# A change to a kernel

A Trainium2 kernel in Tile. Each change is traced through the code before it is run; then its result is given, and at the end why.

## The inputs

From the reference program:

~~~python
D_MODEL = 1024
BATCH = 1
SEQ = 512
DEPTH = 1
GRID_W = 64
CTX_LEN = 256
CONV_W = 1024
CONV_K = 3
N_HEADS = 16
HEAD_DIM = 64
ATTN_W = N_HEADS * HEAD_DIM
WIN_ROWS_MAX = 8
WIN_COLS = 16
ROPE_BASE = 10000.0
EPS = 1e-6
N_BRANCH = 2
IN_SIZES = [CONV_W] * 4 + [ATTN_W] * 4 + [D_MODEL] * N_BRANCH
IN_COLS = sum(IN_SIZES)
K_OFF = 4 * CONV_W + ATTN_W
V_END = 4 * CONV_W + 3 * ATTN_W
MEM_LEN = 256
N_DIFF_HEADS = 4
DIFF_V_DIM = 2 * HEAD_DIM
N_FOX_HEADS = 8
N_MEM_HEADS = 4
MEM_HEAD_DIM = D_MODEL // N_MEM_HEADS
D_FF = 4 * D_MODEL
N_BUCKETS = 32
MAX_DISTANCE = 128
Q_BLOCK = 128
DIFF_QK_W = N_DIFF_HEADS * 2 * HEAD_DIM
DIFF_V_W = N_DIFF_HEADS * DIFF_V_DIM
FOX_W = N_FOX_HEADS * HEAD_DIM
IN_SPLITS = [DIFF_QK_W, DIFF_QK_W, DIFF_V_W, FOX_W, FOX_W, FOX_W, N_FOX_HEADS, D_MODEL, D_MODEL]
IN_COLS_2 = int(sum(IN_SPLITS))
IN_OFFSETS = [int(v) for v in np.cumsum(IN_SPLITS)[:-1]]
_drawn_inputs = setup_inputs
def setup_inputs(seed=0):
    out = dict(first_inputs(seed))
    for name, value in second_inputs(seed + 1).items():
        if name != "x":
            out[name + "_2"] = value
    return out
def setup_inputs(seed=0):
    import zlib
    import numpy as np
    out = dict(_drawn_inputs(seed))
    spreads = {}
    factors = {'conv_b': 7.726,
     'rpb': 8.0,
     'lambda_q1_2': 8.0,
     'lambda_k1_2': 3.715,
     'lambda_q2_2': 3.159,
     'g_subln_2': 8.0,
     'g_mix_2': 3.924,
     'g_mem_q_2': 8.0,
     'g_mem_kv_2': 8.0,
     'g_mlp_2': 8.862,
     'g_final_2': 8.749}
    for name, (base, spread) in spreads.items():
        noise = np.random.default_rng([zlib.crc32(name.encode()), seed]).standard_normal(out[name].shape)
        drawn = base * np.exp(spread * noise) if base else spread * noise
        out[name] = __import__('jax').numpy.asarray(drawn.astype(out[name].dtype))
    for name, factor in factors.items():
        out[name] = (out[name] * factor).astype(out[name].dtype)
    return out
~~~

## The kernel

This version passes the check below. Parts that the changes do not touch are left out, as marked.

~~~python
import math
from collections import deque
from contextlib import ExitStack, contextmanager
import numpy as np
import concourse.bacc as bacc
import concourse.bass as bass
import concourse.tile as tile
from concourse import mybir
from concourse.bass_utils import run_bass_kernel_spmd
F32 = mybir.dt.float32
F32R = mybir.dt.float32r
AF = mybir.ActivationFunctionType
ALU = mybir.AluOpType
AX = mybir.AxisListType
PSUM = bass.MemoryType.PSUM
NEG = -1.0e30
EPS = 1e-6
SWAP16 = [i ^ 16 for i in range(32)]
C_BMOD, C_PREG, C_CW, C_CB, C_GKV, C_SUB = 0, 24, 32, 56, 64, 72
NCOL = 73
START = 6
LAG = 30
NORM = 24
EARLY = 2
def weight_order():
    o = []
    kv = [("wkvk", i) for i in range(8)] + [("wkvv", i) for i in range(8)]
    for i in range(16):
        o.append(("wmod", i))
        if i >= START:
            o.append(kv.pop(0))
    o += kv
    o += [("wv", i) for i in range(8)]
    for t in range(8):
        o += [("wink", t), ("winq", t)] + ([("winz", t)] if t < 6 else [])
    o += [("winz", 6), ("winz", 7)] + [("wmod", 16 + i) for i in range(8)]
    for t in range(8):
        o += [("winc", t), ("winx", t), ("winza", t), ("winb", t)]
    for t in range(8):
        o += [("wingb", t), ("woa", t), ("winga", t), ("woc", t)]
    o += [("wo", i) for i in range(8)]
    o += [("w2va", i) for i in range(4)] + [("w2vb", i) for i in range(4)]
    for t in range(4):
        o += [("w2qa", t), ("w2ka", t)]
    for t in range(4):
        o += [("w2qb", t), ("w2kb", t)]
    for t in range(EARLY):
        o += [("w2ga", t), ("w2gb", t)]
    for t in range(EARLY):
        o += [("wdf", t)]
    for t in range(EARLY, 8):
        o += [("w2ga", t), ("w2gb", t), ("wdf", t)]
    o += [("wo2", i) for i in range(8)]
    o += [("wqm", i) for i in range(8)]
    o += [("wom", i) for i in range(8)]
    for half in range(2):
        o += [("w1", 16 * half + i) for i in range(16)]
        o += [("w2", 16 * half + i) for i in range(16)]
    return o
class Net:
    def __init__(self, ctx, tc, I, out):
        self.tc, self.nc, self.I, self.out = tc, tc.nc, I, out
        self.stack = ctx
        self.cst = self.pool("cst", 1)
        self.wr = self.pool("wr", 2)
        self.wh = self.pool("wh", 4)
# ... lines 67 to 72 left out
        self.tps = self.pool("tps", 2, space=PSUM)
        self.dr = self.pool("dr", 1, space=bass.MemoryType.DRAM)
        self.order = weight_order()
        self.pos = self.loaded = self.conved = 0
        self.raw, self.conv = {}, {}
        self.gens = deque()
        self.later = []
        self.done = 0
        self.cnt = 0
        self.pn = 4
        self.lo_pool = 0
    def pool(self, name, bufs, **kw):
        return self.stack.enter_context(self.tc.tile_pool(name=name, bufs=bufs, **kw))
    @contextmanager
    def scope(self):
        old = self.stack
        with ExitStack() as st:
            self.stack = st
            yield
        self.stack = old
    def t(self, pool, shape, name, dt=F32R):
        return pool.tile(list(shape), dt, tag=name, name=name)
    def big(self, name):
        return self.px.tile([128, 2, 8, 512], F32R, tag="x", name=name)
    def s(self, name="s", shape=(128, 512), dt=F32):
        return self.psb.tile(list(shape), dt, tag="s", name=name)
    def m(self, shape=(128, 8), name="m", dt=F32):
        return self.pm.tile(list(shape), dt, tag="m", name=name)
    def accp(self):
        return self.acc.tile([128, 512], F32, tag="acc", name="acc")
    def sp(self):
        return self.sps.tile([128, 512], F32, tag="sp", name="sp")
    def tp(self):
        return self.tps.tile([128, 512], F32, tag="tp", name="tp")
    def matmul(self, *args, **kw):
        return self.tc.keep_in_program_order(self.nc.tensor.matmul(*args, **kw))
    def transpose(self, *args):
        return self.tc.keep_in_program_order(self.nc.tensor.transpose(*args))
    def after(self, n, fn):
        self.later.append((self.done + n, fn))
    def pump(self, n=1):
        self.done += n
        due = [e for e in self.later if e[0] <= self.done]
        self.later = [e for e in self.later if e[0] > self.done]
        for _, fn in due:
            fn()
        self.cnt += n
        while self.cnt >= self.pn:
            self.cnt -= self.pn
            self.step()
    def step(self):
        if self.gens:
            try:
                next(self.gens[0])
            except StopIteration:
                self.gens.popleft()
    def flush(self):
        due, self.later = self.later, []
        for _, fn in due:
            fn()
    def drain(self):
        self.flush()
        while self.gens:
            self.step()
    def pipeline(self, items, stages, lags, ready):
        todo, flight, tick = deque(items), [], 0
        while todo or flight:
            idle = True
            if todo and ready(todo[0]):
                flight.append([todo.popleft(), tick, 0])
            for f in list(flight):
                while f[2] < len(stages) and tick - f[1] >= lags[f[2]]:
                    r = stages[f[2]](f[0])
                    f[2] += 1
                    if r is False:
                        continue
                    if r is not None:
                        yield from r
                    idle = False
                    yield
                if f[2] == len(stages):
                    flight.remove(f)
            tick += 1
            if idle:
                yield
    def ahead(self, load, conv):
        n = len(self.order)
        while self.loaded < min(load, n):
            name, i = self.order[self.loaded]
            if self.loaded < 32:
                t = self.t(self.p0, (128, 1024), "f", F32)
            else:
                t = self.t(self.wr, (128, 1024), "wr", F32)
            self.nc.sync.dma_start(t, self.I[name][i])
            self.raw[self.loaded] = t
            self.loaded += 1
        while self.conved < min(conv, n):
            t = self.raw.pop(self.conved)
            h, l = self.t(self.wh, (128, 1024), "wh"), self.t(self.wl, (128, 1024), "wl")
            self.nc.scalar.copy(h, t)
            e = self.nc.gpsimd if self.lo_pool and self.conved % self.lo_pool == 0 else self.nc.vector
            e.tensor_tensor(l, t, h.bitcast(F32), ALU.subtract)
            self.conv[self.conved] = (h, l)
            self.conved += 1
    def get(self, name, i, look=2):
        assert self.order[self.pos] == (name, i), (self.order[self.pos], name, i)
        p = self.pos
        self.ahead(p + 1, p + 1)
        self.ahead(p + 1 + look, p + 1 + look)
        self.ahead(p + (3 if p >= 32 else 5) + look, 0)
        self.pos += 1
        return self.conv.pop(p)
    def mm3(self, ps, wh, wl, xh, xl, first, last):
        mm = self.matmul
        mm(ps, wh, xh, start=first, stop=False)
        mm(ps, wh, xl, start=False, stop=False)
        mm(ps, wl, xh, start=False, stop=last)
        self.pump(3 if xh.shape[-1] > 256 else 1.5)
    def f_mm(self, ps, w, X, n0, n1, k0=0):
        wh, wl = (t.rearrange("p (k f) -> p k f", k=8) for t in w)
        K = len(X)
        for k in range(K):
            self.mm3(ps, wh[:, k0 + k], wl[:, k0 + k], X[k][:, 0, n0:n1], X[k][:, 1, n0:n1], k == 0, k == K - 1)
    def f_unit(self, name, i, X):
        w = self.get(name, i)
        ps = self.accp()
        self.f_mm(ps, w, X, 0, 512)
        return ps
    def f_units_split(self, units, X, evicts):
        ws = [self.get(*u, look=0) for u in units]
        ps = [self.accp() for _ in units]
        for half in range(2):
            n0 = 256 * half
            if half:
                self.flush()
            for u in range(len(units)):
                self.f_mm(ps[u][:, n0 : n0 + 256], ws[u], X, n0, n0 + 256)
        for u in range(len(units)):
            evicts[u](ps[u])
    def t_phase(self, names, L, evict, tail=1):
        n = len(names)
        accs = [self.accp() for _ in range(4)]
        K = 2 * n
        def part(c, w, u):
            wh, wl = (t.rearrange("p (k f) -> p k f", k=2) for t in w)
            mm = self.matmul
            for i in range(2):
                k = 2 * u + i
                xh, xl = (L[k][:, j, 128 * c : 128 * c + 128] for j in range(2))
                mm(accs[c], xh, wh[:, i], start=k == 0, stop=False)
                mm(accs[c], xh, wl[:, i], start=False, stop=False)
                mm(accs[c], xl, wh[:, i], start=False, stop=k == K - 1)
                self.pump(3)
        for u in range(n - tail):
            w = self.get(*names[u])
            for c in range(4):
                part(c, w, u)
        ws = [self.get(*names[u], look=0) for u in range(n - tail, n)]
        for c in range(4):
            if c == 3:
# ... lines 233 to 236 left out
    def rstd(self, ms, n):
        r = self.m((128, 8), "rstd")[:, :n]
        self.nc.gpsimd.tensor_scalar(r, ms, 1.0, EPS, ALU.mult, ALU.add)
        self.nc.gpsimd.tensor_tensor(r, r, self.nhalf[:, :n], ALU.pow)
        return r
    def hilo(self, dh, dl, src, scale=None):
        nc = self.nc
        if scale is None:
            nc.scalar.copy(dh, src)
            nc.vector.tensor_tensor(dl, src, dh.bitcast(F32), ALU.subtract)
        else:
            nc.scalar.activation(dh, src, AF.Copy if isinstance(scale, float) else AF.Identity, scale=scale)
            nc.vector.scalar_tensor_tensor(dl, src, scale, dh.bitcast(F32), ALU.mult, ALU.subtract)
    def transposes(self, ps, src, n):
        for j in range(n):
            self.transpose(ps[:, 128 * j : 128 * j + 128], src[:, 128 * j : 128 * j + 128], self.ident)
    def norm_to_f(self, c, x, gB, X):
# ... lines 254 to 260 left out
        for h in range(2):
            sl = slice(512 * h, 512 * h + 512)
            nc.vector.scalar_tensor_tensor(xn[h], x[:, sl], r, gB[:, sl], ALU.mult, ALU.mult)
        def turn():
            for h in range(2):
                t = self.tp()
                self.transposes(t, xn[h], 4)
                sl = (slice(4 * h, 4 * h + 4), slice(128 * c, 128 * c + 128))
                self.hilo(X[:, 0, sl[0], sl[1]], X[:, 1, sl[0], sl[1]], t.rearrange("p (k n) -> p k n", k=4))
        self.after(NORM, turn)
    def bcast(self, pool, name, n=1024):
        t = self.t(pool, (128, 1024), "gB", F32)
        self.nc.sync.dma_start(t[:, :n], self.I[name].to_broadcast([128, n]))
        return t
# ... lines 275 to 315 left out
        nc, I = self.nc, self.I
        t = lambda shape, name, dt=F32: self.t(self.cst, shape, name, dt)
        self.cond = t([128, 16], "cond")
# ... lines 319 to 339 left out
    def col(self, j):
        return self.colv[:, j : j + 1]
    def phase0(self):
        nc, I = self.nc, self.I
# ... lines 344 to 352 left out
        nc.scalar.activation(cm, self.cond, AF.Tanh, scale=0.5)
# ... lines 354 to 359 left out
        def load_x():
            i = len(xs)
            if i < 6:
                x = f4()
                nc.sync.dma_start(x, I["xp"][i] if i < 4 else I["ctx"][i - 4])
                xs.append(x)
        def scaled(x):
            xn = f4()
            ms = self.m((128, 8), "ms")
            nc.scalar.activation(xn, x, AF.Square, scale=1 / 32, accum_out=ms[:, 0:1])
            r = self.rstd(ms[:, 0:1], 1)
            nc.vector.tensor_scalar(x, x, r, None, ALU.mult)
            return x
        MT = [memT[k // 2][:, k % 2] for k in range(8)]
        msb = []
        st = {}
        def mod_unit(i):
            b, kk = divmod(i, 4)
            wh, wl = (t.rearrange("p (k f) -> p k f", k=2) for t in self.get("wmod", i))
            if kk == 0:
                st["mp"] = self.accp()
            mp = st["mp"]
            for j in range(2):
                k = 2 * kk + j
                self.matmul(mp[0:4, :], self.m4[:, k, 0:4], wh[:, j], start=k == 0, stop=False)
                self.matmul(mp[0:2, :], self.m4[:, k, 0:2], wl[:, j], start=False, stop=k == 7)
            if kk == 3:
                mb = self.s("msb", (4, 512))
                nc.scalar.copy(mb, mp[0:4, :])
                msb.append(mb)
        self.mod_unit, self.msb = mod_unit, msb
        def memk(i):
            ps = self.accp()
            self.f_mm(ps[:, :256], self.get("wkvk", i), MT, 0, 256)
            kf = self.s("kf", (128, 2, 256), F32R)
            self.hilo(kf[:, 0], kf[:, 1], ps[:, :256])
            nc.sync.dma_start(self.km_d[i // 2][:, i % 2], kf.bitcast(F32))
# ... lines 397 to 415 left out
        done = []
        for x in mem:
            scaled(x)
        def mem_turn():
            for c in range(2):
                xn = mem[c]
                for k4 in range(2):
                    t = self.tp()
                    self.transposes(t, xn[:, 512 * k4 : 512 * k4 + 512], 4)
                    for j in range(4):
                        k = 4 * k4 + j
                        T = memT[k // 2]
                        self.hilo(T[:, k % 2, 0, 128 * c : 128 * c + 128], T[:, k % 2, 1, 128 * c : 128 * c + 128],
                                  t[:, 128 * j : 128 * j + 128], self.col(C_GKV + k))
# ... lines 430 to 448 left out
        A = self.t(self.cst, [128, 8, 2], "A", F32)
# ... lines 450 to 454 left out
        for k in range(8):
            for src, e, dst, n in ((done[0:4], 0, self.hT[k], 4), (done[4:6], 1, self.hc[k], 2)):
# ... lines 457 to 460 left out
                N = 128 * n
# ... lines 462 to 468 left out
    def bias_tables(self):
# ... lines 470 to 474 left out
        R = self.s("rpb")[0:16, 0:465].rearrange("h (r j) -> h r j", r=15)
        nc.gpsimd.dma_start(R, self.I["rpb"])
        T = [self.t(self.p1, (16, 4, 31, 8), "f", F32) for _ in range(2)]
# ... lines 478 to 487 left out
    def strips(self, rb, oh):
        nc = self.nc
        ps = self.tp()
        self.matmul(ps[0:4, :], rb, oh, start=True, stop=True)
        f = self.t(self.p1, (4, 640), "f", F32)
        nc.vector.tensor_scalar(f[:, 0:512], ps[0:4, :], -1.0, None, ALU.mult)
        nc.vector.memset(f[:, 512:640], -NEG)
        nc.sync.dma_start(self.strip_d, f.unsqueeze(1).to_broadcast([4, 128, 640]))
# ... lines 496 to 521 left out
    def rope(self, ps, rotate=0):
        nc = self.nc
        u, r, w = self.s("u"), self.s("r"), self.s("w")
        nc.vector.tensor_tensor(u, ps, self.cos, ALU.mult)
        nc.vector.stream_shuffle(r, ps, SWAP16)
        nc.gpsimd.tensor_tensor(r, r, self.sin, ALU.mult)
        n = 512 - rotate
        nc.gpsimd.tensor_tensor(w[:, 0:n], u[:, rotate:512], r[:, rotate:512], ALU.add)
        if rotate:
            nc.gpsimd.tensor_tensor(w[:, n:512], u[:, 0:rotate], r[:, 0:rotate], ALU.add)
        return w
    def stack_q(self, pool, src, scale):
        nc = self.nc
        q = self.t(pool, (128, 2, 512), "q")
        for j in range(2):
            b, o = slice(64 * j, 64 * j + 64), slice(64 - 64 * j, 128 - 64 * j)
            nc.scalar.activation(q[b, j], src[b], AF.Copy, scale=scale)
            nc.vector.scalar_tensor_tensor(q[o, j], src[b], scale, q[b, j].bitcast(F32), ALU.mult, ALU.subtract)
        return q
    def stack_k(self, pool, src, n, name):
        nc = self.nc
        k, l = self.t(pool, (128, 2, n), name), self.t(pool, (128, n), name + "l")
        for j in range(2):
            b, o = slice(64 * j, 64 * j + 64), slice(64 - 64 * j, 128 - 64 * j)
            nc.scalar.copy(k[b, j], src[b])
            nc.scalar.copy(k[o, j], src[b])
            nc.vector.tensor_tensor(l[b], src[b], k[b, j].bitcast(F32), ALU.subtract)
        return k, l
    def scores2(self, s, q, j, cols, kk, kl):
        b = slice(64 * j, 64 * j + 64)
        self.matmul(s, q[:, j, cols], kk, start=True, stop=False)
        self.matmul(s, q[b, j, cols], kl, start=False, stop=True)
    def softmax(self, s, bias, N):
        nc = self.nc
        P = self.s("P")
        mx = self.m((128, 4), "mx")
        nc.vector.tensor_tensor_reduce(P[:, :N], s[:, :N], bias, 1.0, -NEG, ALU.add, ALU.min, mx[:, 0:1])
        nc.scalar.activation(P[:, :N], P[:, :N], AF.Exp, scale=-1.0, bias=mx[:, 0:1], accum_out=mx[:, 1:2])
        nc.vector.reciprocal(mx[:, 2:3], mx[:, 1:2])
        nc.gpsimd.tensor_scalar(P[:, :N], P[:, :N], mx[:, 2:3], 1.0, ALU.mult, ALU.mult)
        return P
    def pv2(self, o, v, PT, cols, blocks, first=False, last=False, parts=(0, 1)):
        for e in parts:
            P = PT[:, e].rearrange("p c i n -> p (c i) n")[:, blocks]
            self.matmul(o[:, cols], v, P, start=first and e == parts[0], stop=last and e == parts[-1])
    def pv_out(self, w, o, j):
        b = slice(64 * j, 64 * j + 64)
        self.nc.scalar.copy(w[b], o[64:128])
        self.nc.vector.tensor_tensor(w[b], o[0:64], w[b], ALU.add)
    def silu2(self, ps):
        z = self.s("z")
        self.nc.scalar.activation(z, ps, AF.Tanh, scale=0.5)
        self.nc.vector.scalar_tensor_tensor(z, z, 1.0, ps, ALU.add, ALU.mult)
        return z
    def phase_attn(self):
        nc = self.nc
        ppt, pp, pc = self.pool("ppt", 2), self.pool("pp", 2), self.pool("pc2", 1)
# ... lines 579 to 584 left out
        st, zs = {}, {}
        items = [dict(t=t, j=j, c=c) for t in range(8) for j in range(2) for c in range(4)]
        def scores(it):
            t, j, c = it["t"], it["j"], it["c"]
            h = 2 * t + j
# ... lines 590 to 599 left out
            else:
                two = lambda x: x.rearrange("p (t n) -> p t n", n=128)[:, 0:4:3]
                self.scores2(s[:, 0:256], q, j, cols, two(kk[:, j]), two(kl[b]))
            self.scores2(s[:, 256:512], q, j, cols, ck[:, j], cl[b])
            it["P"] = self.softmax(s, bias[h % 2][:, c // 3], 512)
        def trans(it):
            h, c = 2 * it["t"] + it["j"], it["c"]
            tp = self.tp()
            self.transposes(tp, it.pop("P"), 4)
            d = [st["PT", h][:, e, c].rearrange("p i n -> p (i n)") for e in range(2)]
            self.hilo(d[0], d[1], tp)
        def pv(it):
            return pv_head(it["t"], it["j"]) if it["c"] == 3 else False
        def pv_head(t, j):
            v = st[t][3]
            PT = st.pop(("PT", 2 * t + j))
            o = self.accp()
            c = lambda a, n=1: slice(128 * a, 128 * (a + n))
            V = lambda kt: v[:, kt, j]
            self.pv2(o, V(4), PT, c(0, 4), slice(2, 16, 4), first=True)
            self.pv2(o, V(1), PT, c(0, 2), slice(1, 5, 3))
            self.pv2(o, V(2), PT, c(1, 2), slice(5, 9, 3))
            yield
            self.pv2(o, V(3), PT, c(2, 2), slice(9, 14, 4))
            self.pv2(o, V(0), PT, c(0), slice(0, 1))
            self.pv2(o, V(0), PT, c(3), slice(12, 13))
            self.pv2(o, V(5), PT, c(0, 4), slice(3, 16, 4), last=True)
            if j == 0:
                st["w", t] = self.s("w")
            self.pv_out(st["w", t], o, j)
            if j == 0:
                return
            while t not in zs:
                yield
            w, z = st.pop(("w", t)), zs.pop(t)
            nc.vector.scalar_tensor_tensor(z[:, 64:512], w[:, 0:448], 0.5, z[:, 64:512], ALU.mult, ALU.mult)
            nc.vector.scalar_tensor_tensor(z[:, 0:64], w[:, 448:512], 0.5, z[:, 0:64], ALU.mult, ALU.mult)
            p = self.t(pc, (128, 2, 512), "pB")
            self.hilo(p[:, 0], p[:, 1], z)
            nc.sync.dma_start(self.pB_d[t], p.bitcast(F32))
            del st[t]
        self.gens.append(self.pipeline(items, [scores, trans, pv], [0, 2, 3], lambda it: it["t"] in st))
        self.pn = 3.7
        self.lo_pool = 0
        for t in range(8):
            v = self.t(pp, (128, 6, 2, 128), "v")
            nc.sync.dma_start(v.bitcast(F32), self.v_d[:, :, 2 * t : 2 * t + 2].rearrange("k p h e -> p k h e"))
            w = self.get("wink", t)
            ps, pk = self.accp(), self.accp()
            self.f_mm(ps, w, self.hT, 0, 512)
            u = self.rope(ps)
            self.f_mm(pk[:, :256], w, self.hc, 0, 256)
# ... lines 652 to 654 left out
            q = self.stack_q(pp, u, -0.125)
            self.after(LAG, lambda t=t, e=(q, k, kc, v): st.__setitem__(t, e))
            if t < 6:
                zs[t] = self.silu2(self.f_unit("winz", t, self.hT))
        for t in (6, 7):
            zs[t] = self.silu2(self.f_unit("winz", t, self.hT))
        for i in range(8):
            self.mod_unit(16 + i)
            self.pump(6)
        for b in range(2):
            ps = self.tp()
            self.matmul(ps, self.sel[0:4, 2:130], self.msb[b][0:4, :], start=True, stop=True)
            sl = slice(512 * b, 512 * b + 512)
            bB, gB = self.s("bB"), self.s("pgB")
            nc.sync.dma_start(bB, self.I["bgt"][:, sl].to_broadcast([128, 512]))
            nc.sync.dma_start(gB, self.I["postg"][:, sl].to_broadcast([128, 512]))
            nc.vector.tensor_tensor(bB, ps, bB, ALU.add)
            nc.vector.tensor_tensor(self.G[:, sl], bB, gB, ALU.mult)
        self.drain()
        self.pn = 4
        self.lo_pool = 0
    def phase_conv(self):
        nc = self.nc
        pab, pu = self.pool("pab", 8), self.pool("pu", 1)
        self.pA, self.pB = ([self.t(pab, (128, 2, 512), n) for _ in range(8)] for n in ("pA", "pB"))
        for t in range(8):
            nc.sync.dma_start(self.pB[t].bitcast(F32), self.pB_d[t])
        for t in range(8):
            ps = self.f_unit("winc", t, self.hT)
            cc = self.s("cc")
            nc.scalar.copy(cc, ps)
            ps = self.f_unit("winx", t, self.hT)
            u = self.t(pu, (128, 528), "u", F32)
            nc.vector.tensor_tensor(u[:, 8:520], ps, cc, ALU.mult)
            nc.vector.tensor_copy(u[:, 0:1], self.zero[:, 0:1])
            nc.vector.tensor_copy(u[:, 1:8], u[:, 512:519])
            nc.vector.tensor_copy(u[:, 520:527], u[:, 9:16])
            nc.vector.tensor_copy(u[:, 527:528], self.zero[:, 0:1])
            v = self.s("v")
            nc.gpsimd.tensor_scalar(v, u[:, 0:512], self.col(C_CW + t), self.col(C_CB + t), ALU.mult, ALU.add)
            nc.vector.scalar_tensor_tensor(v, u[:, 8:520], self.col(C_CW + 8 + t), v, ALU.mult, ALU.add)
            nc.vector.scalar_tensor_tensor(v, u[:, 16:528], self.col(C_CW + 16 + t), v, ALU.mult, ALU.add)
            z = self.silu2(self.f_unit("winza", t, self.hT))
            ps = self.f_unit("winb", t, self.hT)
            nc.vector.tensor_tensor(z, ps, z, ALU.mult)
            nc.gpsimd.tensor_tensor(z, z, v, ALU.mult)
            self.hilo(self.pA[t][:, 0], self.pA[t][:, 1], z, 0.5)
    def phase_merge(self):
        nc = self.nc
        def gated(t, gname, wname, X):
            ps = self.f_unit(gname, t, self.hT)
            g = self.s("g")
            nc.scalar.activation(g, ps, AF.Tanh, scale=0.5)
            ps = self.f_unit(wname, t, X)
            nc.vector.scalar_tensor_tensor(g, g, 1.0, ps, ALU.add, ALU.mult)
            return g
# ... lines 711 to 718 left out
    def res_phase(self, name, L, in_d, gname, out_d, post=None):
# ... lines 720 to 729 left out
        X = self.big("X")
        def ev0(c, ps):
            if post is None:
                nc.vector.tensor_tensor(xin[c][:, 0:512], ps, xin[c][:, 0:512], ALU.add)
                return
            y0[c] = self.s("y0")
            mss[c] = self.m((128, 8), "mss")
            nc.scalar.activation(y0[c], ps, AF.Square, scale=1 / 32, accum_out=mss[c][:, 0:1])
            nc.vector.tensor_copy(y0[c], ps)
# ... lines 739 to 756 left out
    def forget(self):
# ... lines 758 to 769 left out
        nc.vector.tensor_scalar(f, ps[0:8, :], bf, None, ALU.add)
        nc.vector.scalar_tensor_tensor(e, f, -1.0, f, ALU.mult, ALU.max)
        nc.scalar.activation(e, e, AF.Exp, scale=-1.0)
        nc.vector.tensor_scalar(z, e, 2.0, None, ALU.add)
# ... lines 774 to 785 left out
        self.cq = self.t(self.pq2, (128, 32), "cq", F32)
        def turn():
            tp = self.tp()
            for c in range(4):
                self.transpose(tp[:, 8 * c : 8 * c + 8], z[:, 128 * c : 128 * c + 128], self.ident[0:8, 0:8])
            nc.vector.tensor_copy(self.cq, tp[:, 0:32])
        self.after(100, turn)
    def block2_proj(self):
        nc, I = self.nc, self.I
        p2, pp, ppt = self.pool("p2", 4), self.pool("pp2", 3), self.pool("ppt2", 1)
        self.pq2 = self.pool("pq2", 1)
        lv = self.s("lam", (128, 256))
        nc.sync.dma_start(lv, I["lam"].to_broadcast([128, 256]))
# ... lines 799 to 812 left out
        for h in range(4):
            src = bass.AP(tensor=self.strip_d.tensor, offset=self.strip_d.offset + h * 128 * 640 + 127,
                          ap=[[639, 128], [1, 512]])
            if h % 2 == 0:
                sb = self.t(self.py, (128, 2, 512), "sv", F32)
            sl = sb[:, h % 2]
            nc.sync.dma_start(sl, src)
            strip.append(sl)
        va = [self.t(self.py, (128, 2, 512), "sv", F32) for _ in range(2)]
        Va = [va[c // 2][:, c % 2] for c in range(4)]
        self.yf = []
        Vb = [self.t(p2, (128, 8, 2, 64), "vb") for _ in range(4)]
        def ev_b(c, ps):
            self.hilo(Vb[c][:, :, 0], Vb[c][:, :, 1], ps.rearrange("p (h d) -> p h d", d=64))
        self.t_phase([("w2va", i) for i in range(4)], self.h2, lambda c, ps: nc.scalar.copy(Va[c], ps), tail=4)
        self.t_phase([("w2vb", i) for i in range(4)], self.h2, ev_b, tail=1)
        st, S = {}, {}
        def d_scores(it):
            h, c = it["h"], it["c"]
            q, (kk, kl) = st["d", h]
            N = 128 * (c + 1)
            mx, sm = self.m((128, 4), "mx"), self.m((128, 4), "sm")
            Ps = []
            for m in range(2):
# ... lines 837 to 839 left out
                P = self.s("P")
# ... lines 841 to 853 left out
        def d_trans(it):
            n = it["c"] + 1
            tp = self.tp()
            self.transposes(tp, it.pop("P"), n)
            PT = it["PT"] = self.s("PT")
            nc.scalar.copy(PT[:, : 128 * n], tp[:, : 128 * n])
        def d_pv(it):
            h, c = it["h"], it["c"]
            if c == 0:
                S["O", h] = self.accp()
            O = S["O", h]
            PT = it.pop("PT")
            for i in range(c + 1):
                self.matmul(O[:, 128 * c : 128 * c + 128], PT[:, 128 * i : 128 * i + 128],
                                 Va[i][:, 128 * h : 128 * h + 128], start=i == 0, stop=i == c)
            if c == 3:
# ... lines 870 to 878 left out
                nc.vector.tensor_tensor(On.rearrange("p (c d) -> p c d", c=4), O.rearrange("p (c d) -> p c d", c=4),
                                        ss[:, 0:4].unsqueeze(2).to_broadcast([128, 4, 128]), ALU.mult)
        def d_fin(it):
            if "On" not in it:
                return False
            tp = self.tp()
            self.transposes(tp, it.pop("On"), 4)
            y = self.yd[it["h"]]
            self.hilo(y[:, 0], y[:, 1], tp, gs)
            del st["d", it["h"]]
        def x_bias(it):
            t, j, c = it["t"], it["j"], it["c"]
            h = 2 * t + j
            if c == 0:
                nr = S["n", h] = self.s("cum")
                nc.sync.dma_start(nr, self.cum_d[h : h + 1, :].to_broadcast([128, 512]))
                nd = S["nd", h] = self.s("cumd")
                nc.gpsimd.tensor_tensor(nd.rearrange("p (c n) -> p c n", c=4), nr.rearrange("p (c n) -> p c n", c=4),
                                        tri.unsqueeze(1).to_broadcast([128, 4, 128]), ALU.add)
            D = it["D"] = self.s("D")
            cq = self.cq[:, 8 * c + h : 8 * c + h + 1]
            if c:
                nc.gpsimd.tensor_scalar(D[:, : 128 * c], S["n", h][:, : 128 * c], -1.0, cq, ALU.mult, ALU.add)
            sl = slice(128 * c, 128 * c + 128)
            nc.gpsimd.tensor_scalar(D[:, sl], S["nd", h][:, sl], -1.0, cq, ALU.mult, ALU.add)
            if c == 3:
                del S["n", h], S["nd", h]
            return False
        def x_scores(it):
            t, j, c = it["t"], it["j"], it["c"]
            q, (kk, kl) = st["x", t]
            N = 128 * (c + 1)
            if c == 0:
                S["PT", 2 * t + j] = self.t(ppt, (128, 2, 4, 4, 128), "PT")
            b = slice(64 * j, 64 * j + 64)
            s = self.sp()
            self.scores2(s[:, :N], q, j, slice(128 * c, 128 * c + 128), kk[:, j, 0:N], kl[b, 0:N])
            it["P"] = self.softmax(s, it.pop("D")[:, :N], N)
        def x_trans(it):
            h, c = 2 * it["t"] + it["j"], it["c"]
            N = 128 * (c + 1)
            tp = self.tp()
            self.transposes(tp, it.pop("P"), c + 1)
            d = [S["PT", h][:, e, c].rearrange("p i n -> p (i n)")[:, :N] for e in range(2)]
            self.hilo(d[0], d[1], tp[:, :N])
        def x_pv(it):
            if it["c"] < 3:
                return False
            t, j = it["t"], it["j"]
            h = 2 * t + j
            PT = S.pop(("PT", h))
            o = self.accp()
            V = lambda kt: Vb[kt][:, h].rearrange("p e d -> p (e d)")
            self.pv2(o, V(0), PT, slice(0, 512), slice(0, 16, 4), first=True, parts=(0,))
            for kt in range(1, 4):
                self.pv2(o, V(kt), PT, slice(128 * kt, 512), slice(5 * kt, 16, 4))
            self.pv2(o, V(0), PT, slice(0, 512), slice(0, 16, 4), last=True, parts=(1,))
            if j == 0:
                S["w", t] = self.s("w")
            self.pv_out(S["w", t], o, j)
            if j == 1:
                y = self.t(self.py, (128, 2, 512), "sv")
                self.yf.append(y)
                self.hilo(y[:, 0], y[:, 1], S.pop(("w", t)))
                del st["x", t]
        di = [dict(h=h, c=c) for h in range(4) for c in range(4)]
        xi = [dict(t=t, j=j, c=c) for t in range(4) for j in range(2) for c in range(4)]
        self.gens.append(self.pipeline(di, [d_scores, d_trans, d_pv, d_fin], [0, 2, 3, 4], lambda it: ("d", it["h"]) in st))
        self.gens.append(self.pipeline(xi, [x_bias, x_scores, x_trans, x_pv], [0, 1, 3, 4], lambda it: ("x", it["t"]) in st))
        def qk(pre, kind):
            for t in range(4):
                q = self.stack_q(pp, self.f_unit(pre[0], t, self.h2), -0.125)
                k = self.stack_k(pp, self.f_unit(pre[1], t, self.h2), 512, "k")
                self.after(LAG, lambda t=t, e=(q, k): st.__setitem__((kind, t), e))
                if kind == "d" and t == 0:
                    self.forget()
        qk(("w2qa", "w2ka"), "d")
        qk(("w2qb", "w2kb"), "x")
        self.tg = []
        for t in range(EARLY):
            self.tg.append(self.gates(t))
        self.drain()
    def gates(self, t):
        g = self.t(self.ptg, (128, 1024), "tg", F32)
        for i, name in enumerate(("w2ga", "w2gb")):
            ps = self.f_unit(name, t, self.h2)
            self.nc.scalar.activation(g[:, 512 * i : 512 * i + 512], ps, AF.Tanh, scale=0.5)
        return g
    def block2_out(self):
# ... lines 968 to 970 left out
        def merge(t):
            g = self.tg[t]
            w = self.get("wdf", t)
            pd, pf = self.accp(), self.accp()
            self.f_mm(pd, w, self.yd, 0, 512)
            self.f_mm(pf, w, self.yf, 0, 512, k0=4)
            nc.vector.scalar_tensor_tensor(g[:, 0:512], g[:, 0:512], 1.0, pd, ALU.add, ALU.mult)
            nc.vector.scalar_tensor_tensor(g[:, 512:1024], g[:, 512:1024], 1.0, pf, ALU.add, ALU.mult)
            nc.gpsimd.tensor_tensor(g[:, 0:512], g[:, 0:512], g[:, 512:1024], ALU.add)
            p = self.t(pmg, (128, 2, 512), "mg2")
            self.hilo(p[:, 0], p[:, 1], g[:, 0:512], 0.5)
            mg.append(p)
        for t in range(EARLY):
            merge(t)
        for t in range(EARLY, 8):
            self.tg.append(self.gates(t))
            merge(t)
        self.h2 = self.tg = self.yd = self.yf = None
        self.h3 = self.res_phase("wo2", mg, self.x1_d, "gmemq", self.x2_d)
    def mem_attn(self):
        nc = self.nc
        pkv, pq, ppt = self.pool("pkv", 2), self.pool("pqm", 5), self.pool("pptm", 2)
        K, V = [], []
# ... lines 994 to 1001 left out
        st = {}
        def scores(it):
# ... lines 1004 to 1018 left out
            P = it["P"] = self.s("P")
# ... lines 1020 to 1025 left out
        def trans(it):
            tp = self.tp()
            P = it.pop("P")
            for kt in range(2):
                for i in range(2):
                    self.transpose(tp[:, 256 * kt + 128 * i : 256 * kt + 128 * i + 128],
                                        P[:, 256 * i + 128 * kt : 256 * i + 128 * kt + 128], self.ident)
            PT = it["PT"] = self.t(ppt, (128, 2, 512), "PT")
            self.hilo(PT[:, 0], PT[:, 1], tp)
        def pv(it):
            h, c2 = it["h"], it["c2"]
            PT = it.pop("PT")
            o = self.tp()
            for f in range(2):
                for kt in range(2):
                    vh, vl = (V[h][:, kt, e, 128 * f : 128 * f + 128] for e in range(2))
                    ph, pl = (PT[:, e, 256 * kt : 256 * kt + 256] for e in range(2))
                    of = o[:, 256 * f : 256 * f + 256]
                    self.matmul(of, vh, ph, start=kt == 0, stop=False)
                    self.matmul(of, vh, pl, start=False, stop=False)
                    self.matmul(of, vl, ph, start=False, stop=kt == 1)
            for f in range(2):
                d = self.mo[2 * h + f]
# ... lines 1049 to 1053 left out
        def set_q(ps):
            q = self.t(pq, (128, 2, 512), "qm")
            self.hilo(q[:, 0], q[:, 1], ps, 1 / 16)
            qs.append(q)
            if len(qs) == 2:
                st[set_q.h] = (qs[0], qs[1])
                qs.clear()
                set_q.h += 1
        set_q.h = 0
        items = [dict(h=h, c2=c2) for h in range(4) for c2 in range(2)]
        n = 3
        self.f_units_split([("wqm", i) for i in range(n)], self.h3, [set_q] * n)
        self.gens.append(self.pipeline(items, [scores, trans, pv], [0, 2, 3], lambda it: it["h"] in st))
        self.pn = 6
        for i in range(n, 8):
            set_q(self.f_unit("wqm", i, self.h3))
        self.h3 = None
        self.drain()
        self.pn = 4
    def mlp(self):
        nc = self.nc
        px, pa, pg = self.pool("px3", 4), self.pool("pa2", 17), self.pool("pgf", 1)
        gF = self.bcast(pg, "gfinal")
        x = []
        for c in range(4):
            t = self.t(px, (128, 1024), "x3", F32)
            nc.sync.dma_start(t, self.x3_d[c])
            x.append(t)
        mss = [self.m((128, 8), "mss") for _ in range(4)]
        def act(ps, a2):
            r = self.s("r")
            nc.scalar.activation(r, ps, AF.Relu)
            nc.gpsimd.tensor_tensor(r, r, r, ALU.mult)
            t = self.t(pa, (128, 2, 512), "a2")
            self.hilo(t[:, 0], t[:, 1], r)
            a2.append(t)
        for half in range(2):
            a2 = []
            j0 = 0
            if half == 0:
                j0 = 3
                self.f_units_split([("w1", i) for i in range(j0)], self.h4, [lambda ps: act(ps, a2)] * j0)
            for i in range(j0, 16):
                act(self.f_unit("w1", 16 * half + i, self.h4), a2)
            if half == 1:
                self.h4 = None
            for nh in range(2):
                sl = slice(512 * nh, 512 * nh + 512)
                def ev(c, ps):
                    nc.vector.tensor_tensor(x[c][:, sl], ps, x[c][:, sl], ALU.add)
                    if half == 0:
                        return
                    j = self.s("sq")
                    nc.scalar.activation(j, x[c][:, sl], AF.Square, scale=1 / 32, accum_out=mss[c][:, nh : nh + 1])
                    if nh == 0:
                        return
                    ms = mss[c]
                    nc.gpsimd.tensor_tensor(ms[:, 2:3], ms[:, 0:1], ms[:, 1:2], ALU.add)
                    r = self.rstd(ms[:, 2:3], 1)
                    for e in range(2):
                        s2 = slice(512 * e, 512 * e + 512)
                        nc.vector.scalar_tensor_tensor(x[c][:, s2], x[c][:, s2], r, gF[:, s2], ALU.mult, ALU.mult)
                        nc.sync.dma_start(self.out[c][:, s2], x[c][:, s2])
                self.t_phase([("w2", 16 * half + 8 * nh + i) for i in range(8)], a2, ev, tail=4 if half and nh else 1)
def fpack(w):
    n = w.shape[1] // 128
    return np.ascontiguousarray(w.reshape(8, 128, n, 128).transpose(2, 1, 0, 3)).reshape(n, 128, 1024)
def tpack(w):
    kk, nh = w.shape[0] // 256, w.shape[1] // 512
    return np.ascontiguousarray(w.reshape(kk, 2, 128, nh, 512).transpose(3, 0, 2, 1, 4)).reshape(nh * kk, 128, 1024)
def columns(v):
    return v.reshape(-1, 128).T
def layout(d):
    d = {k: np.asarray(v) for k, v in d.items()}
    A = {}
# ... lines 1129 to 1177 left out
    A["cos"] = np.tile(np.cos(ang).astype(f), (2, 1))
    A["sin"] = np.tile((np.sin(ang) * sign).astype(f), (2, 1))
# ... lines 1180 to 1187 left out
def trace(nc, ins, out):
    with tile.TileContext(nc) as tc, ExitStack() as ctx:
        Net(ctx, tc, ins, out).build()
def kernel(**inputs):
    arrays = layout(inputs)
    nc = bacc.Bacc("TRN2", target_bir_lowering=False, num_devices=1)
    ins = {n: nc.dram_tensor(n, a.shape, mybir.dt.from_np(a.dtype), kind="ExternalInput").ap() for n, a in arrays.items()}
    out = nc.dram_tensor("out", (4, 128, 1024), F32, kind="ExternalOutput").ap()
    trace(nc, ins, out)
    r = run_bass_kernel_spmd(nc, [arrays], core_ids=[0])
    return r.results[0]["out"].reshape(1, 512, 1024)
~~~

## The check

Each version is built for the chip and then run in the instruction-level simulator with its race detector on. The run must end, and the outputs must be finite and agree with the reference within bounds. A version can fail by a data race, a semaphore race, a deadlock, NaN or inf, wrong values, a read of memory that it has not written, or a refusal by the build. The simulator fills memory that was never written with NaN and refuses most reads of bytes that still belong to an earlier tile. Tile gives a tile its slot at its first write; tiles of one tag take their slots in the order in which the code first writes them, while other ready work may be reordered; a deadlock over slots is found when the kernel is built.

## Change 1, to the kernel above

~~~diff
--- before.py
+++ after.py
@@ -19,8 +19,13 @@
 C_BMOD, C_PREG, C_CW, C_CB, C_GKV, C_SUB = 0, 24, 32, 56, 64, 72
 NCOL = 73
 START = 6
-LAG = 30
-NORM = 24
+WAIT = object()
+LAG = 6.5
+NORM = 5.0
+PN = 0.85
+SM = 4.0
+TR = 1.8
+DEPTH = 4
 EARLY = 2
 def weight_order():
     o = []
@@ -77,9 +82,8 @@
         self.raw, self.conv = {}, {}
         self.gens = deque()
         self.later = []
-        self.done = 0
-        self.cnt = 0
-        self.pn = 4
+        self.pn = PN
+        self.now = self.last = self.dense = 0.0
         self.lo_pool = 0
     def pool(self, name, bufs, **kw):
         return self.stack.enter_context(self.tc.tile_pool(name=name, bufs=bufs, **kw))
@@ -104,22 +108,25 @@
         return self.sps.tile([128, 512], F32, tag="sp", name="sp")
     def tp(self):
         return self.tps.tile([128, 512], F32, tag="tp", name="tp")
-    def matmul(self, *args, **kw):
-        return self.tc.keep_in_program_order(self.nc.tensor.matmul(*args, **kw))
+    def matmul(self, out, lhsT, rhs, **kw):
+        n = out.free_size() / 2400
+        self.now += max(0.107, n) if rhs.dtype == F32R else 2 * max(0.107, 2 * n)
+        return self.tc.keep_in_program_order(self.nc.tensor.matmul(out, lhsT, rhs, **kw))
     def transpose(self, *args):
+        self.now += 0.109
         return self.tc.keep_in_program_order(self.nc.tensor.transpose(*args))
-    def after(self, n, fn):
-        self.later.append((self.done + n, fn))
-    def pump(self, n=1):
-        self.done += n
-        due = [e for e in self.later if e[0] <= self.done]
-        self.later = [e for e in self.later if e[0] > self.done]
+    def after(self, us, fn):
+        self.later.append((self.now + us, fn))
+    def pump(self):
+        due = [e for e in self.later if e[0] <= self.now]
+        self.later = [e for e in self.later if e[0] > self.now]
         for _, fn in due:
             fn()
-        self.cnt += n
-        while self.cnt >= self.pn:
-            self.cnt -= self.pn
+        self.dense += self.now - self.last
+        while self.dense >= self.pn:
+            self.dense -= self.pn
             self.step()
+        self.last = self.now
     def step(self):
         if self.gens:
             try:
@@ -132,18 +139,23 @@
             fn()
     def drain(self):
         self.flush()
-        while self.gens:
+        self.until(lambda: not self.gens)
+    def until(self, cond):
+        while not cond():
+            t = self.now
             self.step()
+            if self.now == t:
+                self.now += 0.2
     def pipeline(self, items, stages, lags, ready):
-        todo, flight, tick = deque(items), [], 0
+        todo, flight = deque(items), []
         while todo or flight:
             idle = True
-            if todo and ready(todo[0]):
-                flight.append([todo.popleft(), tick, 0])
             for f in list(flight):
-                while f[2] < len(stages) and tick - f[1] >= lags[f[2]]:
+                while f[2] < len(stages) and self.now - f[1] >= lags[f[2]]:
                     r = stages[f[2]](f[0])
-                    f[2] += 1
+                    if r is WAIT:
+                        break
+                    f[1], f[2] = self.now, f[2] + 1
                     if r is False:
                         continue
                     if r is not None:
@@ -152,7 +164,12 @@
                     yield
                 if f[2] == len(stages):
                     flight.remove(f)
-            tick += 1
+            if todo and len(flight) < DEPTH and ready(todo[0]):
+                it = todo.popleft()
+                stages[0](it)
+                flight.append([it, self.now, 1])
+                idle = False
+                yield
             if idle:
                 yield
     def ahead(self, load, conv):
@@ -187,7 +204,7 @@
         mm(ps, wh, xh, start=first, stop=False)
         mm(ps, wh, xl, start=False, stop=False)
         mm(ps, wl, xh, start=False, stop=last)
-        self.pump(3 if xh.shape[-1] > 256 else 1.5)
+        self.pump()
     def f_mm(self, ps, w, X, n0, n1, k0=0):
         wh, wl = (t.rearrange("p (k f) -> p k f", k=8) for t in w)
         K = len(X)
@@ -222,7 +239,7 @@
                 mm(accs[c], xh, wh[:, i], start=k == 0, stop=False)
                 mm(accs[c], xh, wl[:, i], start=False, stop=False)
                 mm(accs[c], xl, wh[:, i], start=False, stop=k == K - 1)
-                self.pump(3)
+                self.pump()
         for u in range(n - tail):
             w = self.get(*names[u])
             for c in range(4):
@@ -638,10 +655,12 @@
             self.hilo(p[:, 0], p[:, 1], z)
             nc.sync.dma_start(self.pB_d[t], p.bitcast(F32))
             del st[t]
-        self.gens.append(self.pipeline(items, [scores, trans, pv], [0, 2, 3], lambda it: it["t"] in st))
-        self.pn = 3.7
+            st["done", t] = True
+        self.gens.append(self.pipeline(items, [scores, trans, pv], [0, SM, TR], lambda it: it["t"] in st))
+        self.pn = PN
         self.lo_pool = 0
         for t in range(8):
+            self.until(lambda: t < 2 or ("done", t - 2) in st)
             v = self.t(pp, (128, 6, 2, 128), "v")
             nc.sync.dma_start(v.bitcast(F32), self.v_d[:, :, 2 * t : 2 * t + 2].rearrange("k p h e -> p k h e"))
             w = self.get("wink", t)
@@ -660,7 +679,7 @@
             zs[t] = self.silu2(self.f_unit("winz", t, self.hT))
         for i in range(8):
             self.mod_unit(16 + i)
-            self.pump(6)
+            self.pump()
         for b in range(2):
             ps = self.tp()
             self.matmul(ps, self.sel[0:4, 2:130], self.msb[b][0:4, :], start=True, stop=True)
@@ -671,7 +690,7 @@
             nc.vector.tensor_tensor(bB, ps, bB, ALU.add)
             nc.vector.tensor_tensor(self.G[:, sl], bB, gB, ALU.mult)
         self.drain()
-        self.pn = 4
+        self.pn = PN
         self.lo_pool = 0
     def phase_conv(self):
         nc = self.nc
@@ -789,7 +808,7 @@
             for c in range(4):
                 self.transpose(tp[:, 8 * c : 8 * c + 8], z[:, 128 * c : 128 * c + 128], self.ident[0:8, 0:8])
             nc.vector.tensor_copy(self.cq, tp[:, 0:32])
-        self.after(100, turn)
+        self.after(24, turn)
     def block2_proj(self):
         nc, I = self.nc, self.I
         p2, pp, ppt = self.pool("p2", 4), self.pool("pp2", 3), self.pool("ppt2", 1)
@@ -886,6 +905,7 @@
             y = self.yd[it["h"]]
             self.hilo(y[:, 0], y[:, 1], tp, gs)
             del st["d", it["h"]]
+            S["done"] = S.get("done", 0) + 1
         def x_bias(it):
             t, j, c = it["t"], it["j"], it["c"]
             h = 2 * t + j
@@ -903,13 +923,11 @@
             nc.gpsimd.tensor_scalar(D[:, sl], S["nd", h][:, sl], -1.0, cq, ALU.mult, ALU.add)
             if c == 3:
                 del S["n", h], S["nd", h]
-            return False
         def x_scores(it):
             t, j, c = it["t"], it["j"], it["c"]
+            x_bias(it)
             q, (kk, kl) = st["x", t]
             N = 128 * (c + 1)
-            if c == 0:
-                S["PT", 2 * t + j] = self.t(ppt, (128, 2, 4, 4, 128), "PT")
             b = slice(64 * j, 64 * j + 64)
             s = self.sp()
             self.scores2(s[:, :N], q, j, slice(128 * c, 128 * c + 128), kk[:, j, 0:N], kl[b, 0:N])
@@ -917,6 +935,10 @@
         def x_trans(it):
             h, c = 2 * it["t"] + it["j"], it["c"]
             N = 128 * (c + 1)
+            if ("PT", h) not in S:
+                if c or ("PT", h - 1) in S:
+                    return WAIT
+                S["PT", h] = self.t(ppt, (128, 2, 4, 4, 128), "PT")
             tp = self.tp()
             self.transposes(tp, it.pop("P"), c + 1)
             d = [S["PT", h][:, e, c].rearrange("p i n -> p (i n)")[:, :N] for e in range(2)]
@@ -941,12 +963,14 @@
                 self.yf.append(y)
                 self.hilo(y[:, 0], y[:, 1], S.pop(("w", t)))
                 del st["x", t]
+                S["done"] += 1
         di = [dict(h=h, c=c) for h in range(4) for c in range(4)]
         xi = [dict(t=t, j=j, c=c) for t in range(4) for j in range(2) for c in range(4)]
-        self.gens.append(self.pipeline(di, [d_scores, d_trans, d_pv, d_fin], [0, 2, 3, 4], lambda it: ("d", it["h"]) in st))
-        self.gens.append(self.pipeline(xi, [x_bias, x_scores, x_trans, x_pv], [0, 1, 3, 4], lambda it: ("x", it["t"]) in st))
+        self.gens.append(self.pipeline(di, [d_scores, d_trans, d_pv, d_fin], [0, SM + 1, TR, 2 * TR], lambda it: ("d", it["h"]) in st))
+        self.gens.append(self.pipeline(xi, [x_scores, x_trans, x_pv], [0, SM, TR], lambda it: ("x", it["t"]) in st))
         def qk(pre, kind):
             for t in range(4):
+                self.until(lambda: S.get("done", 0) >= t + (4 if kind == "x" else 0) - 2)
                 q = self.stack_q(pp, self.f_unit(pre[0], t, self.h2), -0.125)
                 k = self.stack_k(pp, self.f_unit(pre[1], t, self.h2), 512, "k")
                 self.after(LAG, lambda t=t, e=(q, k): st.__setitem__((kind, t), e))
@@ -1063,13 +1087,13 @@
         items = [dict(h=h, c2=c2) for h in range(4) for c2 in range(2)]
         n = 3
         self.f_units_split([("wqm", i) for i in range(n)], self.h3, [set_q] * n)
-        self.gens.append(self.pipeline(items, [scores, trans, pv], [0, 2, 3], lambda it: it["h"] in st))
-        self.pn = 6
+        self.gens.append(self.pipeline(items, [scores, trans, pv], [0, SM, TR], lambda it: it["h"] in st))
+        self.pn = PN
         for i in range(n, 8):
             set_q(self.f_unit("wqm", i, self.h3))
         self.h3 = None
         self.drain()
-        self.pn = 4
+        self.pn = PN
     def mlp(self):
         nc = self.nc
         px, pa, pg = self.pool("px3", 4), self.pool("pa2", 17), self.pool("pgf", 1)
~~~

### Trace

1. The hunks in diff order.
 - Constants: `WAIT`, `LAG`, `NORM`, `PN`, `SM`, `TR`, `DEPTH`, the times in microseconds.
 - `__init__`: the counters `done` and `cnt` become `now`, `last`, `dense`.
 - `matmul`, `transpose`: advance `now`; operands unchanged.
 - `after`, `pump`: keyed by `now`. `drain` uses the new `until`.
 - `pipeline`: lags count from the previous stage, at most `DEPTH` items in flight, `WAIT` retries.
 - `mm3`, `t_phase`: plain `pump()`.
 - `phase_attn`: `until` before tile `v`, key `("done", t)`, new lags.
 - `forget`: `after(24, turn)` for `cq`.
 - `block2_proj`: `S["done"]`, `x_bias` folded into `x_scores`, `PT` (one buffer) allocated in `x_trans`.
 - `mem_attn`: lags and `pn`.

2. The clock. A 512-column F32R matmul adds 512/2400 = 0.213, a 256-column one 0.107. One `mm3` is 0.64 or 0.32, so an old unit is 0.213. In those terms NORM 24 was 5.12 and is 5.0; LAG 30 was 6.4 and is 6.5; 100 was 21.3 and is 24. All printed callers pass three positional operands, which fits `def matmul(self, out, lhsT, rhs, **kw)`. No instruction gains a new operand, engine or memory.

3. Can NORM fire later and leave `X` unwritten at a read? `f_units_split` reads columns 0 to 255 in its first half and calls `self.flush()` before the second. With tail 4 one c issues 24 matmuls, 5.12 in all, above 5.0, so a turn registered before such a block fires by its end, as 24 units did. Transposes only add to `now`. The eviction lines of `t_phase` are partly left out; the threshold is no later than the old one, so the order of turn and read is kept.

4. Re-entry. `pump` runs `step`, which runs stages; no printed stage calls `pump`. Matmuls inside steps are excluded by `self.last = self.now` at the end. `until` does not update `last`, so the first pump after it can run a burst of dozens of steps. Does a burst break anything? Lags are tested on `now`, which moves in the burst only by emitted PE work, and the stages' order is unchanged; the effect is timing alone.

5. Can `until` spin for ever in `phase_attn`? It never fires `later`, so `st[t-2]` must already be there. For t=2: `after(LAG)` for t=0 is followed by `winz 0` (5.12) and t=1's `wink` (5.12), past 6.5. For t=4 the same with `winz 2` and t=3. For t=7, the wait is on ("done", 5): `winz 5` and t=6's `wink` pass 6.5. `zs[5]` exists, since t<6 made it. Head pair 6 waits on `zs[6]` only under later pumps, and `winz 6` follows without an `until`. Idle turns add 0.2, so lags expire. The loop ends each time.

6. Slots of `pp` (two buffers). Tile t's writes come after `("done", t - 2)`, which is set after `del st[t]`, after that pair's last PV. So every reader of the slot's old tile is earlier in the code. The new wait tightens this.

7. Can a pipeline item overtake another? Items start in order, so an earlier item's f[1] is smaller, and the list is walked in order with no yield after a failed test. Trans of c=2 thus precedes trans of c=3, and PV at c=3 follows by TR. `pv_head` reads only blocks that were written. `WAIT` leaves f unchanged through `break`, so the stage is retried.

8. `stages[0](it)` discards the result. If a first stage were a generator it would never run. `x_scores` is not one; `scores` and `d_scores` are partly left out, and their printed lines assign `it["P"]` or build `Ps` with no yield. Nothing printed makes this a fault.

9. `x_trans` with one `PT` buffer. Trip h=0, c=0: no ("PT", 0), no ("PT", -1), allocate. h=1, c=0: while ("PT", 0) is in `S`, WAIT; c=1 and c=2 of h=1 wait through `c`. Item (0,3) stands ahead of them, needs only TR, and pops `PT`; its PV matmuls are emitted whole before the next allocation. Four flight places suffice: (0,3), (1,0), (1,1), (1,2). No cycle.

10. `qk` counts with `pp2` at three buffers. Head n (0 to 7) waits for done ≥ n-2, so heads 0 to n-3 are finished, which frees the slot of n-3. n=3 needs d head 0; n=4 needs two; n=6 needs all four d; n=7 needs one x. Each needed head's `after` is followed by at least one further pair of units, 10.2 over 6.5, so it is in `st`. `S["done"] += 1` in `x_pv` follows four d increments because the d generator is first in the deque. No KeyError.

11. `cq`. Written by `turn` at 24 after `forget`; read by `x_bias`. The x generator starts after d head 3, whose units end after three more pairs, 6 × 5.12 = 30.7. So the turn is emitted first, and the read finds written bytes.

12. The shared tag "s". `softmax` P tiles live from scores to trans; `DEPTH` caps them at 4, where the old ticks kept 2 or 3. Peak in x: three P, `cum`, `cumd`, `D`, a new P, `w`: 8. The old peak was about 6, with D prepared one tick ahead. In `phase_attn` the peak at rope is u, r, w, four P, one PV `w`, and at most one `zs`: 9. The old backlog had fewer P but no earlier wait on done pairs, so `zs` was not smaller. The buffer count of `psb` is on a left-out line, so this sum cannot be closed against it; overflow could show as a slot deadlock at build.

13. PSUM. `O` holds one `acc` tile over a d head as before; main code holds one or two while stepping. Per the Trainium skill's PSUM page, a `first_mm` clears the has_written bits of its whole bank in the quadrants it writes. Does the new interleaving open two groups in one bank? `pv_head` keeps its own `acc` tile, and its two-part yield stays inside that tile; in `O` each column block completes (`stop=i == c`) inside one stage. `scores2` finishes each region before the next start. Order on PE is kept by `keep_in_program_order`.

14. `mem_attn`: `pqm` has 5 buffers, 8 q tiles. q5 and q6 need head 0's scores, q7 needs head 1's. After the split, unit i=3 pumps 5.12, about 6 steps; head 0's two items start on the first two. Head 1 becomes ready at q3; units 4 to 6 give some 18 steps, and flight has two free places. Its scores are emitted before q7. This closes.

15. Weighing. Waits, counts and single-buffer logic all close on printed lines. The riskiest new access is the first write of a "s" tile while four P tiles are held, bounded by `len(flight) < DEPTH`; its room is unseen. The next is the `PT` reuse, closed by `("PT", h - 1) in S` returning `WAIT`. The forecast is a pass, with a slot deadlock as the main alternative.

Verdict before the run: it passes the check (chance of passing: 73 in 100).

### Result

The version passed the check.

## Why change 1 passed

A near version deadlocked:

~~~text
DeadlockException: Deadlock detected!
Tile PT_8873 (needed by I-8953, InstTensorCopy from kernel.py::259) is waiting for a slot of tag 'PT' (without tag= or offset=, a tile's tag is its name) of pool 'ppt2' (bufs=1); all of that tag's slots are held by PT_8727.
Tile tp_8977 (needed by I-8978, InstMatmult from kernel.py::116) is waiting for a slot of tag 'tp' (without tag= or offset=, a tile's tag is its name) of pool 'tps' (bufs=2); all of that tag's slots are held by tp_8951, tp_8958.
[cut]
~~~

From that version to this one:

~~~diff
--- before.py
+++ after.py
@@ -20,4 +20,5 @@
 NCOL = 73
 START = 6
+WAIT = object()
 LAG = 6.5
 NORM = 5.0
@@ -153,4 +154,6 @@
                 while f[2] < len(stages) and self.now - f[1] >= lags[f[2]]:
                     r = stages[f[2]](f[0])
+                    if r is WAIT:
+                        break
                     f[1], f[2] = self.now, f[2] + 1
                     if r is False:
@@ -926,6 +929,4 @@
             q, (kk, kl) = st["x", t]
             N = 128 * (c + 1)
-            if c == 0:
-                S["PT", 2 * t + j] = self.t(ppt, (128, 2, 4, 4, 128), "PT")
             b = slice(64 * j, 64 * j + 64)
             s = self.sp()
@@ -935,4 +936,8 @@
             h, c = 2 * it["t"] + it["j"], it["c"]
             N = 128 * (c + 1)
+            if ("PT", h) not in S:
+                if c or ("PT", h - 1) in S:
+                    return WAIT
+                S["PT", h] = self.t(ppt, (128, 2, 4, 4, 128), "PT")
             tp = self.tp()
             self.transposes(tp, it.pop("P"), c + 1)
~~~

The likeliest break was the single `PT` slot of `ppt2` (bufs=1). `x_trans` first writes a head's `PT` through `hilo`, and `x_pv` at c=3 reads it. TR=1.8 separates head h's last transposes from its PV. The next head's `x_trans` falls due SM=4.0 after its own scores, so it can come due inside those 1.8.

The near version had no guard. Its message fits: `PT_8873`, needed by an `InstTensorCopy` (likely the `scalar.copy` in `hilo`), waits while `PT_8727` holds the only slot. `tp_8951` and `tp_8958` hold both `tp` slots, likely because their copies need that `PT`. `tp_8977` then stalls a PE instruction, likely the next transpose. The PV matmuls that would free `PT_8727` stand behind it, since `keep_in_program_order` fixes PE order.

Here `if c or ("PT", h - 1) in S:` returns `WAIT` before any transposes, and `if r is WAIT: break` leaves the stage to be retried. `x_pv` pops the key and emits all its matmuls in one call without a yield, so the next `PT` is first written after those reads in code order.

The earlier kernel was protected by ticks: with lags 3 and 4, PV of (h, 3) and the transposes of (h+1, 0) fall on one tick, and the older item runs first. The deciding rule, slot at first write, comes from the task's checker description.

On a chip. No chip run of this version is shown, and a pass in the simulator leaves that open.

The trace in hindsight. The forecast was right. Step 9 decided it: `PT` reuse is held by `WAIT`, item (0,3) runs ahead and pops the key, and four flight places, (0,3), (1,0), (1,1), (1,2), make no cycle. The near run confirms that risk.

Recounted: 24 × 0.213 = 5.12, 6 × 5.12 = 30.7, 5.12 / 0.85 is about 6 steps, and the x peak is 8 tiles.

The pass settles the doubt of step 12: tag "s" has room for this order. Steps 3, 8, 12 and 14 rested partly on left-out lines (`t_phase`, the scores stages, the buffer count of `psb`). Step 15 put tag "s" above `PT`; the near run failed at `PT`.

To carry over. When a software pipeline's lags change from ticks to elapsed time, check each single-buffered tile: the next item's first write must come, in code order, after the last read of the old tile where that read would otherwise stand, in PE's fixed order, behind work that waits for the write.
